# A change to a kernel

A Trainium2 kernel in raw Bass. Each change is traced through the code before it is run; then its result is given, and at the end why.

## The inputs

From the reference program:

~~~python
D_MODEL = 1024
BATCH = 1
SEQ = 256
DEPTH = 2
HEAD_DIM = 64
Q_BLOCK = 128
MLA_HEADS = 4
MLA_Q_RANK = 256
MLA_KV_RANK = 128
MLA_NOPE = 64
MLA_ROPE = 32
MLA_QK = MLA_NOPE + MLA_ROPE
MLA_V = 64
ROPE_THETA = 10000.0
SWA_Q_HEADS = 8
SWA_KV_HEADS = 2
SWA_WINDOW = 128
SB_HEADS = 4
WIDTH_A = MLA_HEADS * MLA_V
WIDTH_B = SWA_Q_HEADS * HEAD_DIM
WIDTH_C = SB_HEADS * HEAD_DIM
MIX_WIDTH = WIDTH_A + WIDTH_B + WIDTH_C
COLS_A = MLA_Q_RANK + MLA_KV_RANK + MLA_ROPE
COLS_B = (SWA_Q_HEADS + 2 * SWA_KV_HEADS) * HEAD_DIM
COLS_C = 3 * SB_HEADS * HEAD_DIM
IN_COLS = COLS_A + COLS_B + COLS_C
D_FF = 2816
N_EXPERTS = 8
TOP_K = 2
D_FF_EXPERT = 3584
MOE_BLOCK = 256
N_DENSE = (DEPTH + 1) // 2
N_MOE = DEPTH // 2
RMS_EPS = 1e-6
NEG = -1e30
kernel_name = "hybrid_mla_swa_stickbreaking_moe"
_drawn_inputs = setup_inputs
def setup_inputs(seed: int = 0) -> dict:
    keys = jax.random.split(jax.random.key(seed), 22)
    def nrm(i, shape, scale):
        return jax.random.normal(keys[i], shape, jnp.float32) * scale
    def gain(i, shape):
        return 1.0 + nrm(i, shape, 0.02)
    L = DEPTH
    return {
        "x": nrm(0, (BATCH, SEQ, D_MODEL), 1.0),
        "attn_norm_g": gain(1, (L, D_MODEL)),
        "w_in": nrm(2, (L, D_MODEL, IN_COLS), D_MODEL ** -0.5),
        "mla_cq_norm_g": gain(3, (L, MLA_Q_RANK)),
        "mla_w_uq": nrm(4, (L, MLA_Q_RANK, MLA_HEADS * MLA_QK), MLA_Q_RANK ** -0.5),
        "mla_ckv_norm_g": gain(5, (L, MLA_KV_RANK)),
        "mla_w_ukv": nrm(6, (L, MLA_KV_RANK, MLA_HEADS * (MLA_NOPE + MLA_V)), MLA_KV_RANK ** -0.5),
        "mla_qn_g": gain(7, (L, MLA_QK)),
        "mla_kn_g": gain(8, (L, MLA_QK)),
        "swa_qn_g": gain(9, (L, HEAD_DIM)),
        "swa_kn_g": gain(10, (L, HEAD_DIM)),
        "swa_sinks": nrm(11, (L, SWA_Q_HEADS), 1.0),
        "out_norm_g": gain(12, (L, MIX_WIDTH)),
        "w_out": nrm(13, (L, MIX_WIDTH, D_MODEL), MIX_WIDTH ** -0.5),
        "ffn_norm_g": gain(14, (L, D_MODEL)),
        "dense_w_gate": nrm(15, (N_DENSE, D_MODEL, D_FF), D_MODEL ** -0.5),
        "dense_w_up": nrm(16, (N_DENSE, D_MODEL, D_FF), D_MODEL ** -0.5),
        "dense_w_down": nrm(17, (N_DENSE, D_FF, D_MODEL), D_FF ** -0.5),
        "router_w": nrm(18, (N_MOE, D_MODEL, N_EXPERTS), D_MODEL ** -0.5),
        "moe_w_gate": nrm(19, (N_MOE, N_EXPERTS, D_MODEL, D_FF_EXPERT), D_MODEL ** -0.5),
        "moe_w_up": nrm(20, (N_MOE, N_EXPERTS, D_MODEL, D_FF_EXPERT), D_MODEL ** -0.5),
        "moe_w_down": nrm(21, (N_MOE, N_EXPERTS, D_FF_EXPERT, D_MODEL), D_FF_EXPERT ** -0.5),
    }
def setup_inputs(seed=0):
    import zlib
    import numpy as np
    out = dict(_drawn_inputs(seed))
    spreads = {}
    factors = {'mla_cq_norm_g': 5.825,
     'mla_ckv_norm_g': 3.363,
     'mla_qn_g': 6.924,
     'mla_kn_g': 4.023,
     'swa_qn_g': 3.949,
     'swa_kn_g': 2.982,
     'ffn_norm_g': 2.784}
    for name, (base, spread) in spreads.items():
        noise = np.random.default_rng([zlib.crc32(name.encode()), seed]).standard_normal(out[name].shape)
        drawn = base * np.exp(spread * noise) if base else spread * noise
        out[name] = __import__('jax').numpy.asarray(drawn.astype(out[name].dtype))
    for name, factor in factors.items():
        out[name] = (out[name] * factor).astype(out[name].dtype)
    return out
~~~

## The kernel

This version passes the check below. Parts that the changes do not touch are left out, as marked.

~~~python
from contextlib import ExitStack
import numpy as np
import concourse.bass as bass
from concourse import mybir
F32 = mybir.dt.float32
F32R = mybir.dt.float32r
I32 = mybir.dt.int32
U32 = mybir.dt.uint32
ALU = mybir.AluOpType
ACT = mybir.ActivationFunctionType
AX = mybir.AxisListType
P = 128
D = 1024
T = 256
TT = T // P
KD = D // P
DEPTH = 2
HD = 64
QR, KVR, NOPE, ROPE = 256, 128, 64, 32
HA, HB, HKV, HC = 4, 8, 2, 4
# ... lines 21 to 24 left out
C_BK = C_BQ + HB * HD
C_BV = C_BK + HKV * HD
# ... lines 27 to 29 left out
IN_COLS = C_CV + HC * HD
COL_CHUNKS = [(0, C_BQ), (C_BQ, 512), (C_BQ + 512, 512), (C_BQ + 1024, 512)]
FF = 2816
NE = 8
FE = 3584
CH = 512
NCH = FE // CH
# ... lines 37 to 57 left out
RING = 7
UNIT = KD * CH
UNITS = []
# ... lines 61 to 69 left out
GU_COLS = [min(2 * CH, FE - n) for n in range(0, FE, 2 * CH)]
NGU = len(GU_COLS)
MOE_UNITS = []
# ... lines 73 to 81 left out
PIECE = 1024
# ... lines 83 to 86 left out
def pieces_of(units, widths):
    pieces, first, last = [], {}, {}
    for kind, c in units:
        first[kind, c] = len(pieces)
        pieces += [((kind, c), r) for r in range(widths[c] * KD // PIECE)]
        last[kind, c] = len(pieces) - 1
    return pieces, first, last
DENSE_UNITS = [("gate", 0), ("up", 0)]
for _c in range(1, len(FF_CHUNKS)):
    DENSE_UNITS += [("gate", _c), ("up", _c), ("down", _c - 1)]
DENSE_UNITS.append(("down", len(FF_CHUNKS) - 1))
L_PIECES, L_FIRST, L_LAST = [], [], []
for _l in range(DEPTH):
    _pieces = pieces_of([("out", 0), ("out", 1)] + (DENSE_UNITS if _l % 2 == 0 else []),
                        [CH, CH] + FF_CHUNKS[2:])
# ... lines 102 to 105 left out
UP_AT = 10
IN_PIECES = [(n, r) for n in range(len(COL_CHUNKS)) for r in range(KD // 2)]
U_FIRST, U_LAST = {}, {}
# ... lines 109 to 114 stand in the diff
RANK_AT = []
for _s in range(NE):
    RANK_AT.append(N_FULL + SMALL_AT.index(_s) if _s in SMALL_AT else _s - sum(n < _s for n in SMALL_AT))
BIG, LITTLE = 3, 2
CAPACITY = [BIG * STRIP] * N_FULL + [LITTLE * STRIP] * (NE - N_FULL)
ROUNDS = 2
assert CAPACITY[0] + ROUNDS * BIG * STRIP >= T and NE * (CAPACITY[-1] + ROUNDS * BIG * STRIP) >= T
# ... lines 122 to 127 stand in the diff
class Progress:
    def __init__(self, name, marks):
        self.name, self.marks, self.n, self.loop, self.start = name, marks, 0, None, 0
    def step(self, key=None):
        self.n += 1
        if key is not None:
            self.marks[key] = (self.name, self.loop, self.start, self.n - self.start if self.loop else self.n)
        return 1
# ... lines 136 to 146 left out
    def at(self, key, it=None, back=0):
# ... lines 148 to 163 left out
def trunk_program(nc, known, x, cst, smalls, w_in, w_uq, w_ukv, w_out, dense_g, dense_u, dense_d, moe_g, moe_u,
# ... lines 165 to 167 left out
    with ExitStack() as ctx:
# ... lines 169 to 173 left out
        xres = sb("xres", [P, TT, D])
# ... lines 175 to 199 left out
        ps = ctx.enter_context(nc.psum_tensor("ps", [P, 8, 512], F32))
        with ExitStack() as stage:
            def sb_stage(name, shape, dt=F32):
                return stage.enter_context(nc.sbuf_tensor(name, shape, dt))
            cols = sb_stage("cols", [P, TT, IN_COLS])
            scratch = sb_stage("scratch", [P, 8 * SEG])
            mla_v = sb_stage("mla_v", [P, TT, HA * HD])
            with ExitStack() as projection:
                in_hT_lo, in_hi, in_lo = (projection.enter_context(nc.sbuf_tensor(n, shape, F32R)) for n, shape in (
                    ("in_hT_lo", [P, KD, T]), ("in_hi", [P, IN_SPLIT, PIECE]), ("in_lo", [P, IN_SPLIT, PIECE])))
            mla_T = sb_stage("mla_T", [P, 2 * HA, T])
            swa_qT = sb_stage("swa_qT", [P, HB // 2, T])
            swa_kT = sb_stage("swa_kT", [P, T])
            stick_qT = sb_stage("stick_qT", [P, HC // 2, T])
            stick_kT = sb_stage("stick_kT", [P, HC // 2, T])
            stick = sb_stage("stick", [P, HC, SEG])
        with ExitStack() as stage:
            def sb_stage(name, shape, dt=F32):
                return stage.enter_context(nc.sbuf_tensor(name, shape, dt))
            d_hi = sb_stage("d_hi", [P, SPLIT, PIECE], F32R)
            d_lo = sb_stage("d_lo", [P, SPLIT, PIECE], F32R)
            hT_hi = sb_stage("hT_hi", [P, KD, T], F32R)
            hT_lo = sb_stage("hT_lo", [P, KD, T], F32R)
            hid_hi = sb_stage("hid_hi", [P, 2, 4 * T], F32R)
            hid_lo = sb_stage("hid_lo", [P, 2, 4 * T], F32R)
        with ExitStack() as stage:
            def sb_stage(name, shape, dt=F32):
                return stage.enter_context(nc.sbuf_tensor(name, shape, dt))
# ... lines 228 to 235 stand in the diff
        probsT = hT[:, :, :].rearrange("p k t -> p (k t)")[:, 0:4 * SEG].rearrange("p (h s) -> p h s", h=4)
        qk = xn[:, :, :].rearrange("p a d -> p (a d)")[:, 0:TT * 2 * HA * QK].rearrange(
            "p (a h d) -> p a h d", a=TT, h=2 * HA)
# ... lines 239 to 244 left out
        swa_sq = [scratch[:, c0:c0 + 640] for c0 in (0, 1792)]
# ... lines 246 to 250 left out
        rows, y = xn[:, 0, :], xn[:, 1, 0:BIG * T]
# ... lines 252 to 263 left out
        ident = C("ident")
        pe_done, act_done, dve_done = sem("pe_done"), sem("act_done"), sem("dve_done")
        pe_p, act_p, dve_p = (Progress(n, marks) for n in ("pe", "act", "dve"))
        at = counts.at
# ... lines 268 to 272 left out
        result_ready, out_stored = sem("result_ready"), sem("out_stored")
# ... lines 274 to 284 left out
        def moe_loaded(g, s, n, it=None):
# ... lines 286 to 288 left out
                return slot_loaded[l], 16 * (used + (s * M_UNITS + n) // M_RING + 1)
            used += sum(moe_slot_no(0, *divmod(m, M_UNITS)) == l for m in range(NE * M_UNITS))
            return slot_loaded[l], it * (16 * M_UNITS // RING) + 16 * (used + n // RING + 1)
        def before(g, s, it, *what):
# ... lines 293 to 298 stand in the diff
            return (dve_done if a == 0 else act_done), at(("cols_sb", l, n, a))
        def probs_in_sbuf(l, kind, h):
            return (dve_done if h % 2 else act_done), at(("pT" + kind, l, h))
        block = ctx.enter_context(nc.Block())
        def unit_source(kind, l, n, dst):
            if kind == "in":
                a, w = COL_CHUNKS[n]
                return (dst[:, 0:KD * w].rearrange("p (k n) -> p k n", k=KD),
                        w_in[l].rearrange("(k p) n -> p k n", p=P)[:, :, a:a + w])
            if kind == "out":
                return (dst.rearrange("p (k n) -> p k n", k=KD),
                        w_out[l].rearrange("(k p) n -> p k n", p=P)[:, :, n * CH:(n + 1) * CH])
            w = min(CH, FF - n * CH)
            if kind == "down":
                return (dst[:, 0:w // P * D].rearrange("p (j n) -> p j n", n=D),
                        dense_d[l // 2, n * CH:n * CH + w, :].rearrange("(j p) n -> p j n", p=P))
            src = dense_g if kind == "gate" else dense_u
            return (dst[:, 0:KD * w].rearrange("p (k n) -> p k n", k=KD),
                    src[l // 2].rearrange("(k p) n -> p k n", p=P)[:, :, n * CH:n * CH + w])
        @block.sync
        def _(sp):
            for a in range(TT):
                sp.dma_start(xres[:, a, :], x[0, a * P:(a + 1) * P, :]).then_inc(x_loaded, 16)
            sp.dma_start(ident, cst[:, 0:P]).then_inc(ident_loaded, 16)
# ... lines 323 to 326 left out
            def free(no):
                kind, l, n = UNITS[no - RING]
# ... lines 329 to 342 left out
            def expert_units(g):
                for n in range((ROUNDS if g else 1) * NE * M_UNITS):
                    s, m = divmod(n, M_UNITS)
                    kind, c, h = MOE_UNITS[m]
# ... lines 347 to 359 left out
                    rank = s % NE if g else RANK_AT[s]
# ... lines 361 to 367 left out
                    else:
                        rows, cols = UNIT // GU_COLS[c] * P, slice(c * 2 * CH, c * 2 * CH + GU_COLS[c])
# ... lines 370 to 378 left out
            for q in range(2 * TT):
                a, part = q // 2, slice(q % 2 * CH, (q % 2 + 1) * CH)
                sp.wait_ge(result_ready, q + 1)
                sp.dma_start(out[0, a * P:(a + 1) * P, part], xres[:, a, part]).then_inc(out_stored, 16)
            sp.wait_ge(out_stored, 16 * 2 * TT)
        @block.tensor
        def _(pe):
# ... lines 386 to 389 left out
            def transposes(l, what):
                b0 = 4 if what == "ffn_n" else 0
# ... lines 392 to 405 left out
            def layer_mixers(l):
# ... lines 407 to 416 left out
                def cols_chunk(n):
# ... lines 418 to 421 left out
                    for r in range(KD // 2):
# ... lines 423 to 428 left out
                        for a in range(TT):
                            for k in (2 * r, 2 * r + 1):
                                part, tokens = slice(k % 2 * w, (k % 2 + 1) * w), slice(a * P, (a + 1) * P)
# ... lines 432 to 501 left out
                for h in range(HC):
                    pe.wait_ge(dve_done, at(("sp", l, h)))
                    pe.matmul(ps[:, 4 + h, 0:T], C("neg_tri"), stick[:, h, 0:T], start=False, stop=False,
                              skip_group_check=True)
                    pe.matmul(ps[:, 4 + h, P:T], C("neg_ones"), stick[:, h, T:SEG], start=False, stop=False,
                              skip_group_check=True)
                    ins = pe.matmul(ps[:, 4 + h, T:SEG], C("neg_tri"), stick[:, h, T:SEG], start=False, stop=True,
                                    skip_group_check=True)
# ... lines 510 to 514 left out
                def values(pT, bank, c0, v, key):
                    pe.matmul(ps[:, bank, c0:c0 + HD], pT[:, 0:P], v[0], start=True, stop=True, skip_group_check=True)
                    pe.matmul(ps[:, bank, 256 + c0:256 + c0 + HD], pT[:, P:T], v[0], start=True, stop=False,
                              skip_group_check=True)
                    ins = pe.matmul(ps[:, bank, 256 + c0:256 + c0 + HD], pT[:, T:SEG], v[1], start=False, stop=True,
                                    skip_group_check=True)
# ... lines 521 to 537 left out
                for h in range(HB):
                    bank = (6, 7, 0, 1, 3, 6, 7, 0)[h]
# ... lines 540 to 556 left out
                for q in range(N_OUT):
# ... lines 558 to 561 left out
                    for a in range(TT):
                        for k in (2 * r, 2 * r + 1):
                            part, tokens = slice(k % 2 * CH, (k % 2 + 1) * CH), slice(a * P, (a + 1) * P)
# ... lines 565 to 569 left out
            def dense(l):
                pe.wait_ge(dve_done, at(("proj_add", l, 3)))
                for q in range(N_OUT, len(L_PIECES[l])):
# ... lines 573 to 592 left out
                    else:
                        ks = PIECE // w
                        for j in range(w // P):
                            bank = (0 if kind == "gate" else 2) + j // 2
# ... lines 597 to 620 left out
            def experts(g):
                def gather(s, it=None):
                    pe.wait_ge(dve_done, at((g, s, "pick"), it))
                    for n in range(2):
                        for a in range(TT):
                            dims = slice(n * CH, (n + 1) * CH)
                            pe.matmul(ps[:, 6 + n, :], pick[:, a, :], xn_hi[:, a, dims], start=a == 0, stop=False,
                                      skip_group_check=True)
# ... lines 629 to 637 left out
                def unit(s, it, n):
                    kind, c, h = MOE_UNITS[n]
                    w = moe_slot(g, s, n)
                    nt = strips(g, s)
                    if n == U_FIRST[kind, c]:
                        if kind == "d":
                            if c == 0 and (g or s):
                                pe.wait_ge(act_done, at((g, s, "y"), it))
                            pe.wait_ge(act_done, at((g, s, "hidT", c // 2), it))
                        elif kind == "g":
                            if c:
                                pe.wait_ge(act_done, at((g, s, "silu", c - 1), it))
                            elif g or s:
                                pe.wait_ge(act_done, before(g, s, it, "hidT", NGU - 1))
                        else:
                            if c:
                                pe.wait_ge(dve_done, at((g, s, "hid", c - 1), it))
                            elif g or s:
                                pe.wait_ge(dve_done, before(g, s, it, "hid", NGU - 1))
                                pe.wait_ge(dve_done, at((g, s, "add", 3), it))
                    pe.wait_ge(*moe_loaded(g, s, n, it))
# ... lines 659 to 687 stand in the diff
                    pe.wait_ge(dve_done, at((g, s, "hid", c), it))
                    if c == 0 and (g or s):
                        pe.wait_ge(dve_done, at((g, s, "add", 3), it))
                    elif c == 1:
                        pe.wait_ge(act_done, at((g, s, "hidT", 0), it))
                    elif c == 2:
                        pe.wait_ge(act_done, at((g, s, "pick_gT"), it))
                    elif c == 3:
                        pe.wait_ge(act_done, at((g, s, "silu", c), it))
                    for j in range(strips(g, s) * wide // P):
                        b = j // 4 + (6 if c < NGU - 1 else 0)
                        ins = pe.transpose(ps[:, b, j % 4 * P:(j % 4 + 1) * P], hid[:, j * P:(j + 1) * P], ident)
# ... lines 700 to 710 stand in the diff
                    pe.wait_ge(dve_done, at((g, s, "xgT_d")) if g == 0 else before(g, s, it, "xgT_d"))
                    for n in range(M_UNITS):
                        unit(s, it, n)
# ... lines 714 to 720 left out
                        if n == GATHER_AFTER and (g or s < NE - 1):
                            pe.wait_ge(act_done, at((g, s, "hidT", 2), it))
# ... lines 723 to 734 left out
                else:
# ... lines 736 to 740 left out
                    with pe.Fori(0, ROUNDS * NE) as e:
                        expert(None, e)
                    pe_p.leave(ROUNDS * NE)
# ... lines 744 to 757 stand in the diff
                scatter(BIG).then_inc(last_scatter, 1)
            pe.wait_ge(ident_loaded, 16)
            layer_mixers(0)
# ... lines 761 to 769 left out
        def _(act):
            more = []
            def rstd_of(v, r, key):
                act.wait_ge(dve_done, at((key, "ms")))
                nc.scalar.activation(r, v, ACT.Ln).then_inc(act_done, act_p.step())
                act.wait_ge(act_done, counts.own(act_p))
                nc.scalar.activation(r, r, ACT.Exp, scale=-0.5).then_inc(act_done, act_p.step((key, "r0")))
# ... lines 777 to 799 left out
            def transposed_hi(l, what, gain, hi, with_lead=None):
                b0 = 4 if what == "ffn_n" else 0
# ... lines 802 to 818 left out
            def cols_out(l, n):
                a0, w = COL_CHUNKS[n]
                act.wait_ge(pe_done, at(("in_piece", l, 4 * n + 3)))
                nc.scalar.activation(cols[:, 1, a0:a0 + w], ps[:, 4 + (n * 2 + 1) % 4, 0:w], ACT.Copy).then_inc(act_done, act_p.step(("cols_sb", l, n, 1)))
            def layer_mixers(l):
# ... lines 824 to 885 left out
                def exps(slot, nm, acc, key):
                    nc.scalar.activation(S[:, slot, 0:P], S[:, slot, 0:P], ACT.Exp, bias=nm[0],
                                                    accum_out=acc[0]).then_inc(act_done, act_p.step())
                    nc.scalar.activation(S[:, slot, P:SEG], S[:, slot, P:SEG], ACT.Exp, bias=nm[1],
                                                    accum_out=acc[1]).then_inc(act_done, act_p.step(key))
                def mean_squares(mixers):
# ... lines 892 to 894 left out
                    for a in range(TT):
                        for i in mixers:
                            c0, w = ((0, 256), (256, 512), (768, 256))[i]
# ... lines 898 to 964 left out
            def experts(g):
                def rows_out(s, it=None):
# ... lines 967 to 970 left out
                    for k in range(KD // 2):
                        nc.scalar.activation(xgT[:, k, :], ps[:, 6, k * P:(k + 1) * P], ACT.Copy,
                                             scale=G("ffn_g", DEPTH - 1)[:, k:k + 1]).then_inc(act_done, act_p.step((g, s, "xgT_a")))
                def expert(s, it=None):
                    nt = strips(g, s)
                    if g or s:
                        act.wait_ge(pe_done, before(g, s, it, "unit", M_UNITS - 1))
                        w = strips_before(g, s) * T
                        nc.scalar.activation(y[:, 0:w], ps_flat[:, 4 * CH:4 * CH + w],
                                             ACT.Copy).then_inc(act_done, act_p.step((g, s, "y")))
                    for c in range(NGU):
                        w = nt * GU_COLS[c] // STRIPS
                        act.wait_ge(pe_done, at((g, s, "unit", U_LAST["g", c]), it))
                        nc.scalar.activation(sig[:, 0:w], ps_flat[:, 0:w], ACT.Silu).then_inc(act_done, act_p.step((g, s, "silu", c)))
                        act.wait_ge(pe_done, at((g, s, "hid_T", c), it))
                        b0 = 6 * CH if c < NGU - 1 else 0
# ... lines 987 to 993 stand in the diff
                    if g or s < NE - 1:
                        rows_out(s if g else s + 1, it)
                if g == 0:
# ... lines 997 to 1011 left out
            def last_y_out():
                act.wait_ge(pe_done, at((0, NE - 1, "unit", M_UNITS - 1)))
                nc.scalar.activation(y, ps_flat[:, 4 * CH:4 * CH + BIG * T], ACT.Copy).then_inc(last_y, 1)
# ... lines 1015 to 1026 left out
        def _(dve):
# ... lines 1028 to 1030 left out
            def refine(v, r, t, key):
                dve.wait_ge(act_done, at((key, "r0")))
                nc.vector.scalar_tensor_tensor(t, r, -0.5, r, ALU.mult, ALU.mult).then_inc(dve_done, dve_p.step())
                dve.wait_ge(dve_done, own())
                nc.vector.tensor_tensor(t, t, v, ALU.mult).then_inc(dve_done, dve_p.step())
                dve.wait_ge(dve_done, own())
                nc.vector.scalar_tensor_tensor(r, t, 1.5, r, ALU.add, ALU.mult).then_inc(dve_done, dve_p.step((key, "r")))
                dve.wait_ge(dve_done, own())
            def row_norm(l, what):
                dve.wait_ge(act_done, at((what, l, "sq", 1)))
                nc.vector.tensor_scalar(stat[:, 2:4], stat[:, 0:2], EPS, None, ALU.add).then_inc(dve_done, dve_p.step(((what, l), "ms")))
                dve.wait_ge(dve_done, own())
                refine(stat[:, 2:4], stat[:, 4:6], stat[:, 90:92], (what, l))
                nc.vector.tensor_scalar(xn[:, 0, :], xres[:, 0, :], stat[:, 4:5], None,
                                        ALU.mult).then_inc(dve_done, dve_p.step((what, l, 0)))
            def transposed_out(l, what, gain):
                for b in (2, 3):
                    dve.wait_ge(pe_done, at((what + "_T", l, b)))
                    for i in range(2):
                        k = 2 * b + i
                        nc.vector.tensor_scalar(hT[:, k, :], ps[:, 4 + b, i * T:(i + 1) * T], gain[:, k:k + 1],
                                                           None, ALU.mult).then_inc(dve_done, dve_p.step((what + "_done", l, b) if i else None))
            def transposed_lo(l, what, gain, hi, lo, with_rest=None):
                b0 = 4 if what == "ffn_n" else 0
# ... lines 1055 to 1069 left out
            def cols_out(l, n):
                a0, w = COL_CHUNKS[n]
                dve.wait_ge(pe_done, at(("in_piece", l, 4 * n + 3)))
                nc.vector.tensor_copy(cols[:, 0, a0:a0 + w], ps[:, 4 + (n * 2) % 4, 0:w]).then_inc(dve_done, dve_p.step(("cols_sb", l, n, 0)))
            def layer_mixers(l):
# ... lines 1075 to 1081 left out
                nc.vector.tensor_scalar(stat[:, 10:14], stat[:, 6:10], EPS, None, ALU.add).then_inc(dve_done, dve_p.step((("cq", l), "ms")))
                dve.wait_ge(dve_done, own())
                refine(stat[:, 10:14], stat[:, 14:18], stat[:, 90:94], ("cq", l))
                for a in range(TT):
                    for i, (c0, w) in enumerate(((0, QR), (C_CKV, KVR))):
                        nc.vector.tensor_scalar(cols[:, a, c0:c0 + w], cols[:, a, c0:c0 + w],
                                                           stat[:, 14 + 2 * a + i:15 + 2 * a + i], None, ALU.mult).then_inc(dve_done, dve_p.step(("cq_n", l)))
# ... lines 1089 to 1091 left out
                for c in range(2):
                    nc.vector.tensor_scalar(cqT[:, c, :], ps[:, 0, c * T:(c + 1) * T],
                                                       G("cq_g", l)[:, c:c + 1], None, ALU.mult).then_inc(dve_done, dve_p.step())
                nc.vector.tensor_scalar(ckvT, ps[:, 1, 0:T], G("ckv_g", l), None, ALU.mult).then_inc(dve_done, dve_p.step(("cqT", l)))
# ... lines 1096 to 1099 left out
                for a in range(TT):
# ... lines 1101 to 1104 left out
                    nc.vector.tensor_copy(
                        qk[:, a, HA:, NOPE:],
                        cols[:, a, C_KPE:C_BQ].rearrange("p (o d) -> p o d", o=1).broadcast_to([P, HA, ROPE])).then_inc(dve_done, dve_p.step(("kv_in", l, a)))
                in_rest(l, range(13, 14))
                dve.wait_ge(dve_done, own())
                for a in range(TT):
# ... lines 1111 to 1113 left out
                    for i, name in enumerate(("qn_g", "kn_g")):
                        part = qk[:, a, i * HA:(i + 1) * HA, :]
# ... lines 1116 to 1143 left out
                for a in range(TT):
# ... lines 1145 to 1149 left out
                    part = cols[:, a, C_BK:C_BV].rearrange("p (g d) -> p g d", d=HD)
# ... lines 1151 to 1239 left out
                for n in range(2):
# ... lines 1241 to 1244 left out
                    for a in range(TT):
                        part = xres[:, a, n * CH:(n + 1) * CH]
# ... lines 1247 to 1259 left out
            def dense(l):
                for q in range(N_OUT + SPLIT, len(L_PIECES[l]) + 2):
                    if q < len(L_PIECES[l]):
                        rest(l, q)
                    for c in range(len(FF_CHUNKS)):
# ... lines 1265 to 1269 left out
                        if q == L_LAST[l]["up", c] + SPLIT:
                            dve.wait_ge(dve_done, own())
                            nc.vector.tensor_tensor(hidden_d[:, 0:w], ps[:, 2:2 + w // 512, :].rearrange("p b n -> p (b n)"),
                                                    gated_d[:, 0:w], ALU.mult).then_inc(dve_done, dve_p.step(("hidden", l, c)))
# ... lines 1274 to 1278 left out
                for a in range(TT):
                    for n in range(2):
                        part = xres[:, a, n * CH:(n + 1) * CH]
                        nc.vector.tensor_tensor(part, ps[:, 4 + 2 * a + n, :], part, ALU.add).then_inc(dve_done, dve_p.step(("ffn_add", l, a)))
            def route():
# ... lines 1284 to 1301 left out
                nc.vector.tensor_scalar(stat_a[:, 38:40], g2, 1.0, None, ALU.add).then_inc(dve_done, dve_p.step())
# ... lines 1303 to 1305 left out
                nc.vector.tensor_tensor(g2, g2, g1, ALU.mult).then_inc(dve_done, dve_p.step())
                dve.wait_ge(dve_done, own())
                one = stat_a[:, 40:72].rearrange("p (i a n) -> p i a n", i=2, a=TT)
                for a in range(TT):
                    for i in range(2):
                        nc.vector.tensor_scalar(one[:, i, a, :], iota8, found[:, a, i:i + 1], None, ALU.is_equal).then_inc(dve_done, dve_p.step())
                        dve.wait_ge(dve_done, own())
                nc.vector.tensor_tensor(sel[:], one[:, 0], one[:, 1], ALU.add).then_inc(dve_done, dve_p.step("selected"))
                dve.wait_ge(dve_done, own())
                for a in range(TT):
                    nc.vector.tensor_scalar(one[:, 0, a, :], one[:, 0, a, :], g1[:, a:a + 1], None, ALU.mult).then_inc(dve_done, dve_p.step())
                    dve.wait_ge(dve_done, own())
                    nc.vector.scalar_tensor_tensor(gates[:, a, :], one[:, 1, a, :], g2[:, a:a + 1],
                                                         one[:, 0, a, :], ALU.mult, ALU.add).then_inc(dve_done, dve_p.step())
# ... lines 1320 to 1325 left out
                nc.vector.scalar_tensor_tensor(rankm,
                                                     ps[:, 2, 0:2 * NE].rearrange("p (a n) -> p a n", a=TT), 1.0,
                                                     sel[:], ALU.add, ALU.mult).then_inc(dve_done, dve_p.step())
                dve.wait_ge(dve_done, own())
                nc.vector.tensor_scalar(rankm, rankm, -1.0, None, ALU.add).then_inc(dve_done, dve_p.step())
                dve.wait_ge(dve_done, own())
            def sort():
                nc.vector.tensor_scalar(keys[:], C("iota")[:, 0:NE], -1.0, KEY_STEP - 1, ALU.mult, ALU.add).then_inc(dve_done, dve_p.step())
                dve.wait_ge(dve_done, own())
                nc.vector.scalar_tensor_tensor(keys[:], ps[:, 2, 2 * NE:3 * NE], KEY_STEP, keys[:], ALU.mult,
                                               ALU.add).then_inc(dve_done, dve_p.step())
                dve.wait_ge(dve_done, own())
                nc.vector.tensor_scalar(keys[:, 0:1], keys[:, 0:1], KEY_FIRST, None, ALU.add).then_inc(dve_done, dve_p.step())
# ... lines 1339 to 1345 left out
                nc.vector.tensor_tensor(is_at, C("iota")[:, 0:NE].rearrange("p (o n) -> p o n", o=1).broadcast_to([P, NE, NE]),
                                        order_f[:].rearrange("p (n o) -> p n o", o=1).broadcast_to([P, NE, NE]),
                                        ALU.is_equal).then_inc(dve_done, dve_p.step())
                dve.wait_ge(dve_done, own())
                for a in range(2 * TT):
                    nc.vector.tensor_tensor(moved[:, a * NE:(a + 1) * NE, :], is_at,
                                            by_expert[:, a:a + 1, :].broadcast_to([P, NE, NE]), ALU.mult).then_inc(dve_done, dve_p.step())
                dve.wait_ge(dve_done, own())
                nc.vector.tensor_reduce(by_rank[:], moved.rearrange("p (a n) e -> p a n e", a=2 * TT), AX.X,
                                        ALU.add).then_inc(dve_done, dve_p.step())
# ... lines 1356 to 1359 left out
                for n in range(ROUNDS):
                    nc.vector.tensor_copy(gate_over[:, :, n * NE:(n + 1) * NE], by_rank[:, TT:2 * TT, :]).then_inc(dve_done, dve_p.step())
                    for r0, r1 in ((0, N_FULL), (N_FULL, NE)):
                        nc.vector.tensor_scalar(rank_over[:, :, n * NE + r0:n * NE + r1], by_rank[:, 0:TT, r0:r1],
                                                -float(CAPACITY[r0] + n * BIG * STRIP), None,
                                                ALU.add).then_inc(dve_done, dve_p.step())
# ... lines 1366 to 1376 left out
            def experts(g):
                iota = C("iota")
                def picks(key, e):
                    if g == 0:
                        r = RANK_AT[e]
                        rank = by_rank[:, 0:TT, r:r + 1] if e else rankm[:, :, 0:1]
                        gate = by_rank[:, TT:2 * TT, r:r + 1] if e else gates[:, :, 0:1]
                        nt = strips(g, e)
                    else:
                        which = slice(0, 1) if key == "first" else bass.ds(e, 1)
                        rank, gate, nt = rank_over[:, :, which], gate_over[:, :, which], BIG
# ... lines 1388 to 1398 stand in the diff
                        nc.vector.tensor_scalar(xgT[:, k, :], ps[:, 7, k % 4 * P:(k % 4 + 1) * P],
                                                G("ffn_g", DEPTH - 1)[:, k:k + 1], None, ALU.mult).then_inc(dve_done, dve_p.step((g, s, "xgT_d")))
                def expert(s, it=None):
# ... lines 1402 to 1411 stand in the diff
                        dve.wait_ge(act_done, at((g, s, "silu", c), it))
                        dve.wait_ge(pe_done, at((g, s, "unit", U_LAST["u", c]), it))
                        nc.vector.tensor_tensor(hid[:, 0:w], ps_flat[:, 2 * CH:2 * CH + w], sig[:, 0:w],
                                                ALU.mult).then_inc(dve_done, dve_p.step((g, s, "hid", c)))
# ... lines 1416 to 1430 left out
                    dve_p.enter(("experts", g))
                    with dve.Fori(0, ROUNDS * NE) as e:
                        expert(None, e)
                    dve_p.leave(ROUNDS * NE)
# ... lines 1435 to 1444 stand in the diff
            route()
            experts(0)
            with dve.If(more[0] > 0):
                experts(1)
            last_adds()
    return marks
def constants():
# ... lines 1452 to 1457 left out
    put("ident", p == n)
# ... lines 1459 to 1467 left out
    before = np.concatenate([p < np.arange(T)[None, :], p < n], 1)
# ... lines 1469 to 1512 left out
~~~

## The check

Each version is built for the chip and then run in the instruction-level simulator with its race detector on. The run must end, and the outputs must be finite and agree with the reference within bounds. A version can fail by a data race, a semaphore race, a deadlock, NaN or inf, wrong values, a read of memory that it has not written, or a refusal by the build. The simulator fills memory that was never written with NaN and refuses most reads of bytes that still belong to an earlier tile.

## Change 1, to the kernel above

~~~diff
--- before.py
+++ after.py
@@ -109,6 +109,7 @@
 for _n, (_kind, _c, _h) in enumerate(MOE_UNITS):
     U_FIRST.setdefault((_kind, _c), _n)
     U_LAST[_kind, _c] = _n
+HALF, HALVES = 64, 2
 STRIP, STRIPS = 32, 4
 N_FULL = 5
 SMALL_AT = (1, 3, 6)
@@ -122,6 +123,7 @@
 KEY_STEP, KEY_FIRST = 8.0, 8192.0
 SCATTER_AFTER = 0
 SCATTER_BANKS = (2, 3, 6, 7)
+STRIP_ORDER = ((0, 0), (0, 2), (1, 1), (1, 3), (1, 0), (1, 2), (0, 1), (0, 3))
 HID_T_AFTER = {U_LAST["u", c] + 1: c for c in range(NGU)}
 PICK_T_AFTER = U_LAST["d", 1] + 1
 GATHER_AFTER = U_FIRST["d", NCH - 3]
@@ -228,8 +230,8 @@
             xgT = sb_stage("xgT", [P, KD, GROUP])
             hidT = sb_stage("hidT", [P, 2, BIG * 2 * P])
             pick = sb_stage("pick", [P, TT, GROUP], F32R)
-            pick_g = sb_stage("pick_g", [P, TT, BIG, STRIPS, STRIP])
-            pick_gT = sb_stage("pick_gT", [P, BIG * TT * P])
+            pick_g = sb_stage("pick_g", [P, TT, 2 * P])
+            pick_gT = sb_stage("pick_gT", [P, 2 * TT * P])
             xn_hi = sb_stage("xn_hi", [P, TT, D], F32R)
             xn_lo = sb_stage("xn_lo", [P, TT, D], F32R)
             more_ring = sb_stage("more_ring", [P, MORE_SLOTS, UNIT])
@@ -293,6 +295,8 @@
             return at((g, s - 1) + what) if g == 0 else at((g, s) + what, it, 1)
         def strips(g, s):
             return LITTLE if g == 0 and s in SMALL_AT else BIG
+        def groups(g, s):
+            return strips(g, s) - 1 if g or s < NE - 1 else 2
         def strips_before(g, s):
             return strips(g, s - 1 if g == 0 else s)
         def cols_in_sbuf(l, n, a):
@@ -659,29 +663,39 @@
                     if kind == "d":
                         for j in range(CH // P):
                             if c < NCH - 1:
-                                quarter, part, parts = c % 2 * 2 + j // 2, j % 2, 2
+                                x0 = j * P + c % 2 * HALF
                             else:
-                                quarter, part, parts = j, 0, 1
-                            for t in range(nt):
-                                x0 = (t * parts + part) * P + quarter * STRIP
-                                for q in range(STRIPS):
-                                    ins = pe.matmul(ps[q * STRIP:(q + 1) * STRIP, 4 + t // 2, t % 2 * T:(t % 2 + 1) * T],
-                                                    hidT[:, c // 2 % 2, x0:x0 + STRIP],
-                                                    w[:, j * D + q * T:j * D + (q + 1) * T],
-                                                    start=c == 0 and j == 0 and t % 2 == 0,
-                                                    stop=c == NCH - 1 and j == CH // P - 1, skip_group_check=True)
+                                x0 = j % 2 * P + j // 2 * HALF
+                            for q in range(HALVES):
+                                ins = pe.matmul(ps[q * HALF:(q + 1) * HALF, 4, :], hidT[:, c // 2 % 2, x0:x0 + HALF],
+                                                w[:, j * D + q * CH:j * D + (q + 1) * CH], start=c == 0 and j == 0,
+                                                stop=c == NCH - 1 and j == CH // P - 1, skip_group_check=True)
+                        for j in range(CH // P if nt == BIG else 0):
+                            if c < NCH - 1:
+                                x0 = (4 + j % 2) * P + (c % 2 * 2 + j // 2) * STRIP
+                            else:
+                                x0 = 2 * P + j * STRIP
+                            for q in range(STRIPS):
+                                ins = pe.matmul(ps[q * STRIP:(q + 1) * STRIP, 5, 0:T], hidT[:, c // 2 % 2, x0:x0 + STRIP],
+                                                w[:, j * D + q * T:j * D + (q + 1) * T], start=c == 0 and j == 0,
+                                                stop=c == NCH - 1 and j == CH // P - 1, skip_group_check=True)
                     else:
-                        cols = GU_COLS[c]
-                        wide, b0 = cols // STRIPS, 0 if kind == "g" else 2
-                        for i in range(UNIT // cols):
-                            k = h * (UNIT // cols) + i
-                            for t in range(nt):
-                                b, c0 = divmod(t * wide, CH)
-                                for q in range(STRIPS):
-                                    ins = pe.matmul(ps[q * STRIP:(q + 1) * STRIP, b0 + b, c0:c0 + wide],
-                                                    xgT[:, k, t * STRIP:(t + 1) * STRIP],
-                                                    w[:, i * cols + q * wide:i * cols + (q + 1) * wide],
-                                                    start=k == 0 and c0 == 0, stop=k == KD - 1, skip_group_check=True)
+                        cols, ks = GU_COLS[c], UNIT // GU_COLS[c]
+                        wide, b0 = cols // HALVES, 0 if kind == "g" else 2
+                        for i in range(ks):
+                            k = h * ks + i
+                            for q in range(HALVES):
+                                ins = pe.matmul(ps[q * HALF:(q + 1) * HALF, b0, 0:wide], xgT[:, k, 0:HALF],
+                                                w[:, i * cols + q * wide:i * cols + (q + 1) * wide],
+                                                start=k == 0, stop=k == KD - 1, skip_group_check=True)
+                        b, c0 = divmod(wide, CH)
+                        for i in range(ks if nt == BIG else 0):
+                            k = h * ks + i
+                            for q in range(STRIPS):
+                                ins = pe.matmul(ps[q * STRIP:(q + 1) * STRIP, b0 + b, c0:c0 + wide // 2],
+                                                xgT[:, k, HALF:HALF + STRIP],
+                                                w[:, i * cols + q * wide // 2:i * cols + (q + 1) * wide // 2],
+                                                start=k == 0 and c0 == 0, stop=k == KD - 1, skip_group_check=True)
                     ins.then_inc(pe_done, pe_p.step((g, s, "unit", n)))
                 def hidden_T(s, it, c):
                     wide = GU_COLS[c] // STRIPS
@@ -700,11 +714,10 @@
                     ins.then_inc(pe_done, pe_p.step((g, s, "hid_T", c)))
                 def gates_T(s, it):
                     pe.wait_ge(act_done, at((g, s, "hidT", 1), it))
-                    for t in range(strips(g, s)):
+                    for t in range(groups(g, s)):
                         for a in range(TT):
                             j = t * TT + a
-                            ins = pe.transpose(ps[:, 6 + j // 4, j % 4 * P:(j % 4 + 1) * P],
-                                               pick_g[:, a, t, :, :].rearrange("p q i -> p (q i)"), ident)
+                            ins = pe.transpose(ps[:, 6, j * P:(j + 1) * P], pick_g[:, a, t * P:(t + 1) * P], ident)
                     ins.then_inc(pe_done, pe_p.step((g, s, "pick_g_T")))
                 def expert(s, it=None):
                     pe.wait_ge(act_done, at((g, s, "xgT_a")) if g == 0 else before(g, s, it, "xgT_a"))
@@ -744,14 +757,16 @@
                     pe.wait_ge(act_done, at((g, None, "xgT_a")))
                     pe.wait_ge(dve_done, at((g, None, "xgT_d")))
             def scatter(nt):
-                for t in range(nt):
-                    for a in range(TT):
-                        for q, bank in enumerate(SCATTER_BANKS):
-                            rows_q = slice(q * STRIP, (q + 1) * STRIP)
-                            ins = pe.matmul(ps[:, bank, a * T:(a + 1) * T],
-                                            pick_gT[rows_q, (t * TT + a) * P:(t * TT + a + 1) * P],
-                                            y[rows_q, t * T:(t + 1) * T], start=t == 0 and a == 0, stop=t == nt - 1,
-                                            skip_group_check=True)
+                for a in range(TT):
+                    for q in range(HALVES):
+                        rows_q = slice(q * HALF, (q + 1) * HALF)
+                        ins = pe.matmul(ps[:, SCATTER_BANKS[a * HALVES + q], :], pick_gT[rows_q, a * P:(a + 1) * P],
+                                        y[rows_q, 0:CH], start=True, stop=nt == LITTLE, skip_group_check=True)
+                for a, q in STRIP_ORDER if nt == BIG else ():
+                    rows_q = slice(q * STRIP, (q + 1) * STRIP)
+                    ins = pe.matmul(ps[:, SCATTER_BANKS[a * HALVES + q // 2], q % 2 * T:(q % 2 + 1) * T],
+                                    pick_gT[rows_q, (TT + a) * P:(TT + a + 1) * P], y[rows_q, CH:CH + T],
+                                    start=False, stop=True, skip_group_check=True)
                 return ins
             def last_scatters():
                 pe.wait_ge(last_y, 1)
@@ -987,7 +1002,7 @@
                         nc.scalar.activation(hidT[:, c % 2, 0:w], ps_flat[:, b0:b0 + w],
                                              ACT.Copy).then_inc(act_done, act_p.step((g, s, "hidT", c)))
                         if c == 1:
-                            w = nt * TT * P
+                            w = groups(g, s) * TT * P
                             act.wait_ge(pe_done, at((g, s, "pick_g_T"), it))
                             nc.scalar.activation(pick_gT[:, 0:w], ps_flat[:, 6 * CH:6 * CH + w],
                                                  ACT.Copy).then_inc(act_done, act_p.step((g, s, "pick_gT")))
@@ -1388,11 +1403,18 @@
                     for a in range(TT):
                         nc.vector.tensor_scalar(pick[:, a, :], iota[:, 0:GROUP], rank[:, a, :], None,
                                                 ALU.is_equal).then_inc(dve_done, dve_p.step((g, key, "pick")))
-                    by_strip = iota[:, 0:nt * STRIP].rearrange("p (t o i) -> p t o i", o=1, i=STRIP).broadcast_to(
-                        [P, nt, STRIPS, STRIP])
+                    by_half = iota[:, 0:HALF].rearrange("p (o i) -> p o i", o=1).broadcast_to([P, HALVES, HALF])
+                    by_strip = iota[:, HALF:HALF + STRIP].rearrange("p (o i) -> p o i", o=1).broadcast_to([P, STRIPS, STRIP])
                     for a in range(TT):
-                        nc.vector.tensor_scalar(pick_g[:, a, 0:nt, :, :], by_strip, rank[:, a, :], gate[:, a, :], ALU.is_equal,
+                        nc.vector.tensor_scalar(pick_g[:, a, 0:P].rearrange("p (q i) -> p q i", q=HALVES), by_half,
+                                                rank[:, a, :], gate[:, a, :], ALU.is_equal,
                                                 ALU.mult).then_inc(dve_done, dve_p.step((g, key, "pick_g")))
+                        out = pick_g[:, a, P:2 * P].rearrange("p (q i) -> p q i", q=STRIPS)
+                        if nt == BIG:
+                            nc.vector.tensor_scalar(out, by_strip, rank[:, a, :], gate[:, a, :], ALU.is_equal,
+                                                    ALU.mult).then_inc(dve_done, dve_p.step((g, key, "pick_g")))
+                        elif e == NE - 1:
+                            nc.vector.memset(out, 0.0).then_inc(dve_done, dve_p.step((g, key, "pick_g")))
                 def gathered_out(s, it=None):
                     dve.wait_ge(pe_done, at((g, s, "gathered", 1), it))
                     for k in range(KD // 2, KD):
@@ -1402,10 +1424,8 @@
                     if g or s:
                         dve.wait_ge(pe_done, at((g, s, "scatter"), it))
                         for q in range(4):
-                            a, n = q // 2, q % 2
-                            part = xres[:, a, n * CH:(n + 1) * CH].rearrange("p (b n) -> p b n", b=2)
-                            b = SCATTER_BANKS[2 * n]
-                            nc.vector.tensor_tensor(part, ps[:, b:b + 2, a * T:(a + 1) * T], part,
+                            part = xres[:, q // 2, q % 2 * CH:(q % 2 + 1) * CH]
+                            nc.vector.tensor_tensor(part, ps[:, SCATTER_BANKS[q], :], part,
                                                     ALU.add).then_inc(dve_done, dve_p.step((g, s, "add", q)))
                     for c in range(NGU):
                         w = strips(g, s) * GU_COLS[c] // STRIPS
@@ -1435,10 +1455,8 @@
             def last_adds():
                 dve.wait_ge(last_scatter, 1)
                 for q in range(4):
-                    a, n = q // 2, q % 2
-                    part = xres[:, a, n * CH:(n + 1) * CH].rearrange("p (b n) -> p b n", b=2)
-                    b = SCATTER_BANKS[2 * n]
-                    nc.vector.tensor_tensor(part, ps[:, b:b + 2, a * T:(a + 1) * T], part, ALU.add).then_inc(result_ready, 1)
+                    part = xres[:, q // 2, q % 2 * CH:(q % 2 + 1) * CH]
+                    nc.vector.tensor_tensor(part, ps[:, SCATTER_BANKS[q], :], part, ALU.add).then_inc(result_ready, 1)
             layer_mixers(0)
             dense(0)
             layer_mixers(1)
~~~

### Trace

1. The hunks in order.
 - Constants `HALF, HALVES = 64, 2` and `STRIP_ORDER` are added.
 - `pick_g` goes from 3·128 to 256 columns per a, and `pick_gT` from 768 to 512 columns.
 - `groups(g, s)` is new.
 - PE `unit` splits each product into a 64-row half part and, for BIG, one 32-row strip. Gate uses banks 0/1, up 2/3, down 4/5.
 - `gates_T` uses bank 6 only.
 - `scatter` uses banks 2, 3, 6, 7, now as (token tile a, feature half).
 - The ACT copy to `pick_gT` changes its width.
 - DVE `picks` changes its layout.
 - DVE `expert` and `last_adds` read one bank per add.

2. Gate and up, c=0. `GU_COLS` is [1024, 1024, 1024, 512], UNIT is 4096, so ks=4 and wide=512. The half part writes `ps[q * HALF:(q + 1) * HALF, b0, 0:wide]`: q=0 gives partitions 0-63, features 0-511; q=1 gives partitions 64-127, features 512-1023. The strip has `divmod(512, 512)` = (1, 0), so bank b0+1, columns 0:256, features q·256. k runs 0-3 for h=0 and 4-7 for h=1, so start falls only at k=0 and stop at k=7. ACT and DVE take w = 3·1024/4 = 768 flat columns, or 512 for LITTLE. Every partition and column of those is written.

3. Gate and up, c=3. cols=512, ks=8, wide=256, and `divmod(256, 512)` is (0, 256): the strip shares the half's bank at columns 256:384, and its `c0==0` test makes start False. Does it add to stale data? The half matmuls at k=0 run first in the same unit; q=0 clears quadrants 0-1 of the bank and q=1 quadrants 2-3, then bits are set on columns 0:256 only. The Trainium skill's PSUM page says `first_mm` clears the bank's bits over the written quadrants, and a matmul without it overwrites where the bit is clear. The strip's k=0 therefore overwrites and the later k add. The strip loop is placed after the whole half loop, so no later start clears its bits. Width 384 agrees with w = 3·512/4.

4. Transposes and down. `hidden_T` makes 6 blocks for c<3: blocks 0-3 hold half features q·512+j·128 in columns q·64+i, and blocks 4-5 hold strip features q·256+(j-4)·128 in columns q·32+i.
 - Down c=0, j=3: half x0 = 384 (q=0, block 3), correct; strip x0 = 5·128+32 = 672, q=1, second block, features 384-511, correct.
 - c=3, j=2: half x0 = 256+64, features 512+256, correct; strip x0 = 4·128+3·32, features 768, correct.
 - c=6: half x0 = `j % 2 * P + j // 2 * HALF`, for j=3 128+64, features 256+128, correct; strip 256+96, features 384, correct.

 The largest end is 5·128+96+32 = 768, the size of a `hidT` slot. LITTLE at c=6 ends at 256, which equals its copied width.

5. Down output. Bank 4 holds 64 tokens × 512 features per half; bank 5 columns 0:256 hold the strip. Start is at c=0, j=0, one per quadrant set, and the groups are in different banks. ACT copies flat 4·CH to 4·CH+768 (or +512), so `y[:, 0:512]` is half and `y[:, 512:768]` is strip. The wait on `"y"` before c=0 remains. Operands are legal: outputs begin at partitions 0/64 or 0/32/64/96, and N is at most 512.

6. Picks. `pick_g[:, a, 0:P]` seen as [P, 2, 64] gets iota 0-63 twice, matching y's q·64+i. `pick_g[:, a, P:2P]` as [P, 4, 32] gets iota 64-95, matching q·32+i. Does a LITTLE expert leave the second group unwritten and then read? `groups` returns 1 for s=1, 3, 6, so `gates_T` transposes two blocks, ACT copies 256 columns, and scatter skips the strip loop. Expert 7 is BIG, so the memset branch is never met. In g=1, nt is BIG and `e == NE - 1` is not evaluated. `groups(1, None)` short-circuits to 2. The local name `out` sits inside `picks` and does not reach the store loop on SP.

7. `gates_T`: j = t·2+a, at most 3, so 512 columns of bank 6; the copy is `groups·256`. `hidden_T` still waits on `"pick_gT"` at c=2 before banks 6/7 are rewritten, and `gates_T` still waits on `hidT` 1. The step that marks `"pick_g"` ends on the last write for a=1, whichever branch ran.

8. Scatter arithmetic. The half matmul for (a, q) has K=64 and writes all 512 columns of bank (2, 3, 6, 7)[2a+q] with start=True: features q·512. Strip (a, q) adds at bank [2a+q//2], columns q%2·256: features q·256. `STRIP_ORDER` contains all eight pairs once. Bits were set on every column by the half, so start=False adds. `xres[:, q // 2, q % 2 * CH...]` with `SCATTER_BANKS[q]` is the same map, and SP's store for q reads the same slice. `nt` comes from the preceding expert; the call is among omitted lines, and `last_scatters` passes BIG, right for expert 7 and for g=1.

9. Row tiles. Does one bank now receive writes from different row tiles at once? Halves: rows 0-63 write banks 2 and 6, rows 64-127 write 3 and 7, so none shared. Strips in order give (rows, bank): (0, 2), (64, 3), (32, 6), (96, 7), (0, 6), (64, 7), (32, 2), (96, 3). The first four follow halves of the same rows and banks. Bank 2's second write uses rows 32, which (32, 6) must release first; (0, 2) is older and MATMULs complete in order. Bank 6's pair is (32, 6) then (0, 6), with only (96, 7) between; (0, 6) is held by row 0, i.e. by (0, 2), not by (32, 6). The PSUM page calls same-bank writes from different row tiles a software duty on silicon. So a brief overlap of banks 6 and 7 is conceivable on the chip. All are on one TensorE queue, and the page also says PSUM writes land in issue order. Whether the check models row-tile concurrency is not shown; this stays a residual risk.

10. Waits around the scatter. Adds still wait on `"scatter"`, and up c=0 and `hidden_T` c=0 wait on `"add", 3`, the last of the four, so all banks 2, 3, 6, 7 are read before reuse. No wait was removed. SBUF use only shrinks (256 columns in each buffer pair member).

11. Weighing: layouts, start flags and widths agree end to end in both expert sizes. The riskiest new access is the strip accumulation into banks 6 and 7 from neighbouring row tiles, answered by in-order PSUM writes on one queue; the same-bank start=False strip at c=3 is closed by the half's k=0 start. The forecast is a pass, with a bank conflict the main alternative.

Verdict before the run: it passes the check (chance of passing: 80 in 100).

### Result

The version failed with a data race.

~~~text
PsumBankConflict: PSUM bank conflict (core 0): PE WRITE(ps) and the earlier PE WRITE(ps) both use PSUM bank 6, partitions 0-31, and nothing orders them: the earlier instruction is PE instruction #3021 and engine PE is only synchronized with PE instructions through #3006. PSUM collision: two Tensor Engine matmuls from different row tiles (stationary operands at SBUF partitions 32 and 0, tiling mode 32x128) write the same PSUM bank quadrant (partitions 0-127 and 0-127) without ordering. The PE array runs different row tiles of one tiling mode concurrently; on trn2 this is NRT error 1004 (PSUM_COLLISION) at 4 or more fp32 columns per matmul and silently wrong sums at 1-2 columns.
Prior Instruction I-5853 :  PE Matmult out=[dt.float32@ps_set+3328:[[4096, 128], [1, 256]]] in=[dt.float32@xn_set+67072:[[2048, 32], [1, 256]], dt.float32@pick_gT_set+16768:[[512, 32], [1, 128]]] start_tensor_calc=False stop_tensor_calc=True tile_size=(32, 128) tile_position=(32, 0) 
Current Instruction I-5855 :  PE Matmult out=[dt.float32@ps_set+3072:[[4096, 128], [1, 256]]] in=[dt.float32@xn_set+1536:[[2048, 32], [1, 256]], dt.float32@pick_gT_set+384:[[512, 32], [1, 128]]] start_tensor_calc=False stop_tensor_calc=True tile_size=(32, 128) tile_position=(0, 0) 
~~~

## Trying a fix

Step 9 found it: I-5853 is `STRIP_ORDER`'s (1, 1), rows 32, columns 256:512 of bank 6; I-5855 is (1, 0), rows 0, columns 0:256. Banks 2, 3 and 7 repeat the slip. Each strip row tile needs its own bank; a semaphore would complicate counts after the conditional.

~~~diff
--- before.py
+++ after.py
@@ -124,5 +124,4 @@
 SCATTER_AFTER = 0
 SCATTER_BANKS = (2, 3, 6, 7)
-STRIP_ORDER = ((0, 0), (0, 2), (1, 1), (1, 3), (1, 0), (1, 2), (0, 1), (0, 3))
 HID_T_AFTER = {U_LAST["u", c] + 1: c for c in range(NGU)}
 PICK_T_AFTER = U_LAST["d", 1] + 1
@@ -759,13 +758,15 @@
             def scatter(nt):
                 for a in range(TT):
-                    for q in range(HALVES):
-                        rows_q = slice(q * HALF, (q + 1) * HALF)
-                        ins = pe.matmul(ps[:, SCATTER_BANKS[a * HALVES + q], :], pick_gT[rows_q, a * P:(a + 1) * P],
-                                        y[rows_q, 0:CH], start=True, stop=nt == LITTLE, skip_group_check=True)
-                for a, q in STRIP_ORDER if nt == BIG else ():
-                    rows_q = slice(q * STRIP, (q + 1) * STRIP)
-                    ins = pe.matmul(ps[:, SCATTER_BANKS[a * HALVES + q // 2], q % 2 * T:(q % 2 + 1) * T],
-                                    pick_gT[rows_q, (TT + a) * P:(TT + a + 1) * P], y[rows_q, CH:CH + T],
-                                    start=False, stop=True, skip_group_check=True)
+                    for q, bank in enumerate(SCATTER_BANKS):
+                        rows_q = slice(q // 2 * HALF, (q // 2 + 1) * HALF)
+                        ins = pe.matmul(ps[:, bank, a * T:(a + 1) * T], pick_gT[rows_q, a * P:(a + 1) * P],
+                                        y[rows_q, q % 2 * T:(q % 2 + 1) * T], start=a == 0, stop=nt == LITTLE,
+                                        skip_group_check=True)
+                for a in range(TT if nt == BIG else 0):
+                    for q, bank in enumerate(SCATTER_BANKS):
+                        rows_q = slice(q * STRIP, (q + 1) * STRIP)
+                        ins = pe.matmul(ps[:, bank, a * T:(a + 1) * T],
+                                        pick_gT[rows_q, (TT + a) * P:(TT + a + 1) * P], y[rows_q, CH:CH + T],
+                                        start=False, stop=True, skip_group_check=True)
                 return ins
             def last_scatters():
@@ -1425,6 +1426,8 @@
                         dve.wait_ge(pe_done, at((g, s, "scatter"), it))
                         for q in range(4):
-                            part = xres[:, q // 2, q % 2 * CH:(q % 2 + 1) * CH]
-                            nc.vector.tensor_tensor(part, ps[:, SCATTER_BANKS[q], :], part,
+                            a, n = q // 2, q % 2
+                            part = xres[:, a, n * CH:(n + 1) * CH].rearrange("p (b n) -> p b n", b=2)
+                            b = SCATTER_BANKS[2 * n]
+                            nc.vector.tensor_tensor(part, ps[:, b:b + 2, a * T:(a + 1) * T], part,
                                                     ALU.add).then_inc(dve_done, dve_p.step((g, s, "add", q)))
                     for c in range(NGU):
@@ -1456,6 +1459,8 @@
                 dve.wait_ge(last_scatter, 1)
                 for q in range(4):
-                    part = xres[:, q // 2, q % 2 * CH:(q % 2 + 1) * CH]
-                    nc.vector.tensor_tensor(part, ps[:, SCATTER_BANKS[q], :], part, ALU.add).then_inc(result_ready, 1)
+                    a, n = q // 2, q % 2
+                    part = xres[:, a, n * CH:(n + 1) * CH].rearrange("p (b n) -> p b n", b=2)
+                    b = SCATTER_BANKS[2 * n]
+                    nc.vector.tensor_tensor(part, ps[:, b:b + 2, a * T:(a + 1) * T], part, ALU.add).then_inc(result_ready, 1)
             layer_mixers(0)
             dense(0)
~~~

Strip q writes only `SCATTER_BANKS[q]`. Half rows 0 use banks 2 and 3, rows 64 use 6 and 7, so no mode has two row tiles in one bank. Only a=0 starts a bank; a=1 overwrites clear columns, then strips add. Both add loops read that layout. Half-to-strip changes between 64-row and 32-row modes remain; the failed run passed one such pair in bank 6. A later, hidden fault is the main risk. Chance of passing: 87 in 100.

The patched version passed the check.

The run confirms that the bank layout passes; the patched version was not run on a chip. The patch cures the fault. It gives up the four full-bank half products, now eight of 256 columns, and the one-bank adds. "Banks 2, 3 and 7 repeat the slip" holds: banks 2 and 3 too take strips from two row tiles of one mode with no wait or drain between. "Each strip row tile needs its own bank": ordering would also do. The semaphore remark guesses at left-out counting lines.

## Why change 1 failed

The Trainium skill's PSUM page decides it: TensorE writes from different row tiles of one tiling mode may not be in one bank and quadrant at once, and software must order them. Before the change, `enumerate(SCATTER_BANKS)` gave each 32-row tile its own bank. A chip is exposed too: the page measured error 1004 at four or more columns, and these have 256. This kernel was not run on a chip.

The trace in hindsight. Step 11 went wrong. Step 9 had found the pair, noting that (0, 6) is held "by (0, 2), not by (32, 6)", and then step 11 dismissed it as "answered by in-order PSUM writes on one queue". Order of start and finish was taken for absence of overlap. The Trainium skill's TensorE page has matmuls on different row groups starting about 4 ns apart and running together, and its PSUM page says the same-bank case raises the error.

Bank 7 has the same pattern as bank 6: (1, 3) on rows 96, then (1, 2) on rows 64, with only (1, 0) between. It likely carries the same hazard; the message names only bank 6. Banks 2 and 3 are shared too; there the later write follows a matmul on its own rows, (1, 1) or (1, 3), that is younger than the first write. That is step 9's argument for bank 2; it names no wait or drain. The message was raised at (1, 0), before the second strip writes to banks 2 and 3, so it does not test the argument.

Step 9 did list rows against bank for the eight entries. Setting that list beside the old `enumerate(SCATTER_BANKS)` would have shown what was lost. The patched version brings that map back for the strips and keeps each bank's strip inside the rows of its half.

To carry over. When a change regroups row-tiled matmuls over PSUM banks, list start row against bank for every matmul: two row tiles of one mode in one bank and quadrant need an ordering, which issue order on TensorE does not by itself give.
